# A change to a kernel

A Trainium2 kernel in raw Bass. Each change is traced through the code before it is run; then its result is given, and at the end why.

## The inputs

From the reference program:

~~~python
D_MODEL = 1024
BATCH = 1
SEQ = 512
DEPTH = 1
D_MIX = D_MODEL
ATTN_QK_DIM = 32
ATTN_V_DIM = 2 * ATTN_QK_DIM
N_ATTN_HEADS = (D_MIX // 2) // ATTN_V_DIM
W_ATTN_QK = N_ATTN_HEADS * 2 * ATTN_QK_DIM
W_ATTN = N_ATTN_HEADS * ATTN_V_DIM
ROT_DIM = ATTN_QK_DIM // 4
ROPE_THETA = 500000.0
Q_BLOCK = 128
POS_OFFSET_MAX = 1024
S5_GROUP_CH = 16
S5_STATE = 64
W_S5 = D_MIX - W_ATTN
S5_GROUPS = W_S5 // S5_GROUP_CH
S5_MIN_STEP = 1e-3
S5_MAX_STEP = 1e-1
D_IN_PROJ = 2 * W_ATTN_QK + W_ATTN + W_S5
N_EXPERTS = 32
TOP_K = 4
D_FF = D_MODEL
SWIGLU_ALPHA = 1.702
SWIGLU_LIMIT = 7.0
MOE_BLOCK = 128
RMS_EPS = 1e-6
kernel_name = "hybrid_diffattn_s5_moe_block"
~~~

The reference program's inputs, by name, type and shape:

~~~text
x: float32 [1, 512, 1024]
c: float32 [1, 1024]
positions: int32 [1, 512]
ada_w: float32 [1, 1024, 6144]
ada_b: float32 [1, 6144]
norm1_w: float32 [1, 1024]
w_in: float32 [1, 1024, 2048]
q_norm_w: float32 [1, 32]
k_norm_w: float32 [1, 32]
lambda_q1: float32 [1, 32]
lambda_k1: float32 [1, 32]
lambda_q2: float32 [1, 32]
lambda_k2: float32 [1, 32]
subln_w: float32 [1, 64]
s5_lambda_re: float32 [1, 2, 32, 64]
s5_lambda_im: float32 [1, 2, 32, 64]
s5_log_step: float32 [1, 2, 32]
s5_b_re: float32 [1, 2, 32, 64, 16]
s5_b_im: float32 [1, 2, 32, 64, 16]
s5_cmat_re: float32 [1, 2, 32, 16, 64]
s5_cmat_im: float32 [1, 2, 32, 16, 64]
s5_d: float32 [1, 512]
s5_glu_w: float32 [1, 512, 512]
s5_glu_b: float32 [1, 512]
s5_out_norm_w: float32 [1, 512]
w_out: float32 [1, 1024, 1024]
norm2_w: float32 [1, 1024]
router_w: float32 [1, 1024, 32]
router_b: float32 [1, 32]
mlp1_w: float32 [1, 32, 1024, 2048]
mlp1_b: float32 [1, 32, 2048]
mlp2_w: float32 [1, 32, 1024, 1024]
mlp2_b: float32 [1, 32, 1024]
~~~

## The kernel

This version passes the check below. Parts that the changes do not touch are left out, as marked.

~~~python
import math
from contextlib import ExitStack
import numpy as np
import concourse.bass as bass
from concourse import mybir
F32 = mybir.dt.float32
F32R = mybir.dt.float32r
BF16 = mybir.dt.bfloat16
I32 = mybir.dt.int32
U32 = mybir.dt.uint32
ALU = mybir.AluOpType
ACT = mybir.ActivationFunctionType
AX = mybir.AxisListType
P = 128
KIB = 1024
S, D = 512, 1024
KT = D // P
NT = S // P
HEADS, QK, DV = 8, 32, 64
ROT_HALF = 4
ROPE_THETA = 500000.0
STEPS = 8
POOL_LAGS = (4, 5, 6, 7, 8)
CHUNKS = S // STEPS
GC, NG, NP = 16, 32, 64
DG = 2 * NG
E, TOPK, FF = 32, 4, 1024
MAXB = S * TOPK // P + E
EPS = 1e-6
LAMBDA_INIT = 0.8 - 0.6 * math.exp(0.0)
C1, C2 = 6.28125, 0.0019350051879882812
C3 = 2 * math.pi - C1 - C2
GELU_A, GELU_B = 2 * math.sqrt(2 / math.pi), 0.044715
ADA_CHUNKS = 6 * D // 512
U_CHUNK, Q_CHUNK, K_CHUNK, V_CHUNK = range(ADA_CHUNKS, ADA_CHUNKS + 4)
RING = 3
W1C, W2C = 16, 8
WCH = W1C + W2C
SPLIT = 6
POOL_LOW = (8, 13, 18, 23)
DVE_LOW = tuple(c for c in range(WCH) if c not in POOL_LOW)
UNUSED = 4096.0
SBUF0 = 16512
def bc(ap, axis, n, shape):
    return ap.unsqueeze(axis).to_broadcast(shape)
class Chain:
    def __init__(self, eng, sem):
        self.eng, self.sem, self.n = eng, sem, 0
    def __call__(self, ins):
        self.n += 1
        ins.then_inc(self.sem, 1)
        self.eng.wait_ge(self.sem, self.n)
    def free(self, ins):
        self.n += 1
        ins.then_inc(self.sem, 1)
    def sync(self):
        self.eng.wait_ge(self.sem, self.n)
def program(nc, I, out, stage=99):
    ctx = ExitStack()
    def at(name, kib, shape, dt=F32):
        return nc.alloc_sbuf_tensor_at(name, shape, dt, offset=SBUF0 + int(kib * KIB))
    def sem(name):
        return ctx.enter_context(nc.semaphore(name))
    with ctx:
        A, B, C, DD, EE, FV = 0, 64, 96, 132, 156, 172
        G = 196
# ... lines 67 to 87 left out
        Y = at("s5_y", A, [P, NG, CHUNKS])
# ... lines 89 to 98 left out
        outM = at("out_ops", C, [P, DG, STEPS + 1, GC])
        mod = at("modulation", DD, [P, 6, D])
        uT = at("u_T", DD, [P, 4, S])
        U = at("u_chunks", DD, [P, NG, CHUNKS])
        P2 = at("p2", EE, [P, GC, DG])
        Q2 = at("q2", EE + 4, [P, GC, DG])
        CP = at("cp", EE + 8, [P, DG, GC])
        CQ = at("cq", EE + 12, [P, DG, GC])
        BB = at("b_nat", FV, [DG, 3, NP * GC])
        tB = at("tmp_b", FV, [P, 1024])
        CC = at("c_nat", FV + 12, [P, 8, 3, NP])
        PW = at("powers", FV + 18, [P, 2, STEPS + 1, DG])
        t1 = at("tmp_1", FV + 22.5, [P, 1024])
        quad = at("quad", FV + 26.5, [DG, 4, 2, NP])
        AF = at("a_f", FV + 28.5, [P, 4, DG])
        lam_t = at("lam_tiles", FV + 22.5, [DG, 16, NP])
        kpad = at("kpad", FV, [GC, NG // 2, 15, GC])
        ccol = at("c_col", FV + 29.5, [P, 4, KT])
        lam_in = at("lam_in", FV + 29.625, [P, 4, QK])
        lam_w = at("lam_w", FV + 30.125, [P, 2, QK])
        posi = at("pos_i", FV + 30.5, [P, NT], I32)
        rope_t = at("rope_tmp", FV + 30.5625, [P, 8, NT, ROT_HALF])
        rope_i = at("rope_int", FV + 31.0625, [P, 64], I32)
        lstep = at("log_step", FV + 31.3125, [DG, 2])
        n1w = at("norm1_w", FV + 16, [P, D])
        pool_tmp = at("tmp_pool", FV + 4, [P, DG, GC])
        hT = at("h_T", EE, [P, KT, S])
        catT = at("cat_T", EE, [P, 8, S])
        qkT = at("qk_T", FV, [P, 2, 4, S])
        vv = at("v", FV + 16, [P, NT, 512])
        xt = at("x_tile", G, [P, 2, D])
        stg = at("qk_stage", G, [P, 2, 512])
        sqb = at("qk_square", G + 4, [P, 2, 512])
        ee = at("probs", G, [P, 2, 2, 512])
# ... lines 133 to 141 left out
        def pack(name, shape, dt=F32):
            t = at(name, packed[0], shape, dt)
            packed[0] += -(-int(np.prod(shape[1:])) * (2 if dt == BF16 else 4) // 32) / 32
            assert packed[0] <= DD
            return t
# ... lines 147 to 194 left out
        def raw(c):
            return w1[:, c, :] if c < W1C else w2[:, c - W1C, :]
        bank = [ctx.enter_context(nc.psum_tensor(f"bank{i}", [P, 512], F32)) for i in range(8)]
        dram = {n: nc.dram_tensor(n, sh, F32, kind="Internal").ap() for n, sh in {
# ... lines 199 to 220 left out
        xv = I["x"][0].rearrange("(j i) d -> i j d", i=STEPS)
        ov = out[0].rearrange("(j i) d -> i j d", i=STEPS)
        def ada_bank(n):
            return (0, 1, 3, 4, 5, 6, 7)[n % 7]
        def low_ready(c, b):
            mine, name = (POOL_LOW, "lo_pool") if c in POOL_LOW else (DVE_LOW, "lo_dve")
            return s[name], b * len(mine) + (mine.index(c) + 1)
        @block.sync
        def _(sp):
# ... lines 230 to 238 left out
            def dense(n):
                if n - RING >= ADA_CHUNKS:
                    sp.wait_ge(s["u_mm"], 4)
                elif n >= RING:
                    sp.wait_ge(s["ada_mm"], n - RING + 1)
                src = ada_v[:, :, n * 512:(n + 1) * 512] if n < ADA_CHUNKS else \
                    win_v[:, :, w_in_at[n] * 512:(w_in_at[n] + 1) * 512]
                sp.dma_start(ring[:, n % RING], src).then_inc(ring_sem[n % RING], 16)
            for n in range(V_CHUNK):
                dense(n)
                if n == 0:
                    sp.dma_start(mod[:].rearrange("p a d -> p (a d)"),
                                 I["ada_b"][0].partition_broadcast(P)).then_inc(s["adab_loaded"], 16)
            for half in range(2):
                sp.wait_ge(s["k_ev"], 8 * (half + 1))
                if half == 0:
                    sp.wait_ge(s["ada_mm"], ADA_CHUNKS)
                gsl = slice(half * NG // 2, (half + 1) * NG // 2)
                for i in range(STEPS):
                    sp.dma_start(toep[i * GC:(i + 1) * GC, gsl, :].rearrange("p g (a c) -> p g a c", c=GC),
                                 kpad[:, :, 7 - i:15 - i, :]).then_inc(s["kp_half"], 16)
                if half == 0:
                    sp.wait_ge(s["kp_half"], 16 * STEPS)
            sp.wait_ge(s["inraw_ready"], 1)
            sp.wait_ge(s["outm_ready"], 2)
            sp.dma_start(n1w[:], I["norm1_w"][0].partition_broadcast(P)).then_inc(s["n1w_loaded"], 16)
            for t in range(NT):
                if t >= 2:
                    sp.wait_ge(s["h_tr"], t - 1)
                for k in range(2):
                    sp.dma_start(xt[64 * k:64 * k + 64, t % 2, :], xv[2 * t + k]).then_inc(s[f"x_loaded{t % 2}"], 16)
            dense(V_CHUNK)
            sp.wait_ge(s["u_ev"], 4)
            sp.dma_start(dram["u_rows"].rearrange("(t p) n -> p t n", p=P), uT[:]).then_inc(s["u_stored"], 16)
            sp.wait_ge(s["u_stored"], 16)
            u_v = dram["u_rows"].rearrange("(g c) (i j) -> i c g j", c=GC, i=STEPS)
            for i in range(STEPS):
                sp.dma_start(U[i * GC:(i + 1) * GC], u_v[i]).then_inc(s["u_loaded"], 16)
            if stage < 3:
                sp.wait_ge(s["u_loaded"], 128)
# ... lines 279 to 289 left out
            for i in range(STEPS):
                sp.dma_start(y_v[i], Y[i * GC:(i + 1) * GC]).then_inc(s["y_stored"], 16)
            sp.wait_ge(s["y_stored"], 128)
            sp.dma_start(yT[:], dram["y_rows"].rearrange("(t p) n -> p t n", p=P)).then_inc(s["y_loaded"], 16)
            sp.dma_start(n2w[:], I["norm2_w"][0].partition_broadcast(P)).then_inc(s["n2w_loaded"], 16)
            sp.dma_start(rw[:], I["router_w"][0].rearrange("(k p) n -> p k n", p=P)).then_inc(s["rw_loaded"], 16)
            sp.dma_start(rb[:], I["router_b"][0].partition_broadcast(P)).then_inc(s["rw_loaded"], 16)
            sp.wait_ge(s["pv_mm"], NT * HEADS)
            for q in range(3):
# ... lines 299 to 303 left out
            for t in range(NT):
                if t >= 2:
                    sp.wait_ge(s["x1_ready"], t - 1)
                for k in range(2):
                    sp.dma_start(xr[64 * k:64 * k + 64, t % 2, :], xv[2 * t + k]).then_inc(s[f"xr_loaded{t % 2}"], 16)
                sp.wait_ge(s["x1_ready"], t + 1)
                sp.dma_start(dram["x1_rows"][t * P:(t + 1) * P, :], x1[:, t % 2, :]).then_inc(s[f"x1_stored{t % 2}"], 16)
# ... lines 311 to 324 left out
            def weights(chunks, n):
                e = sp.value_load(load_expert[0:1, bass.ds(n, 1)], min_val=0, max_val=E - 1)
                first = isinstance(n, int) and n == 0
                if not first:
                    last_block = sp.value_load(load_after[0:1, bass.ds(n, 1)], min_val=0, max_val=MAXB - 1)
                for c in chunks:
                    if not first:
                        sp.wait_ge(*low_ready(c, last_block))
                    half, k = c // KT, c % KT
                    src = I["mlp1_w"][0, bass.ds(e, 1), k * P:(k + 1) * P, half * 1024:half * 1024 + 1024] \
                        if c < W1C else I["mlp2_w"][0, bass.ds(e, 1), k * P:(k + 1) * P, :]
                    sp.dma_start(raw(c), src.rearrange("e p n -> (e p) n")).then_inc(w_loaded[c // 2], 16)
# ... lines 337 to 354 left out
        def _(pool):
# ... lines 356 to 369 left out
            ch.sync()
            pool.dma_start(qkw[:, 0], I["q_norm_w"][0].partition_broadcast(P)).then_inc(s["param_loaded"], 16)
            pool.dma_start(qkw[:, 1], I["k_norm_w"][0].partition_broadcast(P)).then_inc(s["param_loaded"], 16)
            pool.dma_start(subw[:], I["subln_w"][0].partition_broadcast(P)).then_inc(s["param_loaded"], 16)
            for i in range(STEPS):
                pool.dma_start(dcol[i * GC:(i + 1) * GC, :], I["s5_d"][0].rearrange("(g c) -> c g", c=GC)).then_inc(s["param_loaded"], 16)
            pool.dma_start(glub[:], I["s5_glu_b"][0].rearrange("(t p) -> p t", p=P)).then_inc(s["param_loaded"], 16)
            pool.dma_start(outw[:], I["s5_out_norm_w"][0].rearrange("(t p) -> p t", p=P)).then_inc(s["param_loaded"], 16)
            pool.wait_ge(s["sg_ready"], 1)
            pool.wait_ge(s["cq_ready"], 2)
            pool.wait_ge(s["act"], 2)
            for l in POOL_LAGS:
                for di, pwr in ((0, l), (1, 8 - l)):
                    g = slice(di * NG, di * NG + NG)
                    pr, pi = (bc(PW[:, q, pwr, g], 2, GC, [P, NG, GC]) for q in range(2))
                    ch(pool.tensor_tensor(outM[:, g, l, :], CP[:, g, :], pr, ALU.mult))
                    ch(pool.tensor_tensor(pool_tmp[:, g, :], CQ[:, g, :], pi, ALU.mult))
                ch(pool.tensor_tensor(outM[:, :, l, :], outM[:, :, l, :], pool_tmp[:], ALU.add))
            pool.nop().then_inc(s["outm_ready"], 1)
            if stage < 4:
                return
            pool.wait_ge(s["s_mm"], 2 * DG // 8)
            def cmul(dst, x, y, n):
                X = [psq[:, q, x:x + n, :] for q in range(2)]
                Yb = [bc(psq[:, q, y, :], 1, n, [P, n, DG]) for q in range(2)]
                T = scan_w[:, 0:n * DG].rearrange("p (n g) -> p n g", g=DG)
                O = [psq[:, q, dst:dst + n, :] for q in range(2)]
                ch(pool.tensor_tensor(O[0], X[0], Yb[0], ALU.mult))
                ch(pool.tensor_tensor(T, X[1], Yb[1], ALU.mult))
                ch(pool.tensor_tensor(O[0], O[0], T, ALU.subtract))
                ch(pool.tensor_tensor(O[1], X[0], Yb[1], ALU.mult))
                ch(pool.tensor_tensor(T, X[1], Yb[0], ALU.mult))
                ch(pool.tensor_tensor(O[1], O[1], T, ALU.add))
# ... lines 403 to 409 left out
            def view(T, di):
                return T[:, di * NG:(di + 1) * NG, :].rearrange("p g (c m) -> p g c m", m=8)
            def step(x1n, x2n, x1p, x2p, are, aim, sub, shape, keep2=True):
                T = [scan_t[:, q, 0:int(np.prod(shape))].rearrange("p (g c) -> p g c", g=NG) for q in range(4)]
# ... lines 414 to 425 left out
            for di, order, back in dirs:
                V1, V2 = view(S1, di), view(S2, di)
                gs_ = slice(di * NG, (di + 1) * NG)
                def pw(q, k, n):
                    return bc(psq[:, q, k, gs_], 2, n, [P, NG, n])
# ... lines 431 to 437 left out
                for m in range(7) if di == 0 else range(7, 0, -1):
# ... lines 439 to 441 left out
                    step(V1[:, :, dst, m], None, V1[:, :, src, end], V2[:, :, src, end],
                         pw(0, k, 7), pw(1, k, 7), None, [NG, 7], keep2=False)
                pool.nop().then_inc(s["scan_done"], 1)
            if stage < 5:
                return
# ... lines 447 to 473 left out
            pool.iota(iotab[:], pattern=[[1, P]], base=0, channel_multiplier=0,
                      allow_small_or_imprecise_dtypes=True).then_inc(s["bias_ready"], 1)
            if stage < 7:
                return
# ... lines 478 to 482 left out
            def low(c, b):
                pool.wait_ge(s["hi_done"], b * WCH + (c + 1))
                hi, lo = w_split[c % SPLIT]
                pool.tensor_tensor(out=lo[:], in0=raw(c), in1=hi[:].bitcast(F32), op=ALU.subtract).then_inc(s["lo_pool"], 1)
            def gather(first):
                pool.wait_ge(s["idx_ready"], first)
                pool.sem_inc(s["pool"], 1)
                pool.indirect_dma_start(out=xs[:], out_offset=None, in_=dram["h2_rows"],
                                        in_offset=bass.IndirectOffsetOnAxis(ap=idx[:, 0:1], axis=0),
                                        bounds_check=last_token).then_inc(s["xs_loaded"], 16)
            gather(1)
            pool.dma_start(ysb[:, 0:E], dram["h2_rows"][0:P, 0:E]).then_inc(s["y2_stored"], 16)
            with pool.Fori(0, n_blocks) as b:
# ... lines 496 to 509 left out
                pool.indirect_dma_start(out=dram["ys_rows"], in_=ysb[:], in_offset=None,
                                        out_offset=bass.IndirectOffsetOnAxis(ap=idx[:, 2:3], axis=0),
                                        bounds_check=last_row, oob_is_err=False).then_inc(s["y2_stored"], 16)
        @block.scalar
        def _(act):
            ch = Chain(act, s["act"])
            act.dma_start(ccol[:, 0, :], I["c"][0].rearrange("(t p) -> p t", p=P)).then_inc(s["c_loaded"], 16)
            for k, n in enumerate(("lambda_q1", "lambda_q2", "lambda_k1", "lambda_k2")):
                act.dma_start(lam_in[:, k], I[n][0].partition_broadcast(P)).then_inc(s["misc_loaded"], 16)
            pos_v = I["positions"][0].rearrange("(j t h) -> h j t", t=NT, h=2)
            for k in range(2):
                act.dma_start(posi[64 * k:64 * k + 64, :], pos_v[k]).then_inc(s["misc_loaded"], 16)
            act.wait_ge(s["c_loaded"], 16)
            act.activation(ccol[:, 1, :], ccol[:, 0, :], ACT.Sigmoid).then_inc(s["lam_e"], 1)
            act.wait_ge(s["ident_ready"], 1)
            act.wait_ge(s["pool"], 7)
# ... lines 526 to 533 left out
            for b in range(2):
                act.activation(P2[:].rearrange("p c g -> p (c g)")[:, 512 * b:512 * b + 512], bank[4 + b][:], ACT.Identity).then_inc(s["bx_ready"], 1)
                act.activation(Q2[:].rearrange("p c g -> p (c g)")[:, 512 * b:512 * b + 512], bank[6 + b][:], ACT.Identity,
                               scale=sgn[:, 0:1]).then_inc(s["bx_ready"], 1)
            act.wait_ge(s["lam_loaded"], 48)
            ch(act.activation(lstep[:, 1:2], lstep[:, 0:1], ACT.Exp))
            act.activation(lam_t[:, 2, :], lam_t[:, 0, :], ACT.Exp, scale=lstep[:, 1:2]).then_inc(s["act_lam"], 1)
            act.wait_ge(s["act_trig"], 1)
            act.activation(lam_t[:, 4:6, :], lam_t[:, 4:6, :], ACT.Sin).then_inc(s["lam_e"], 1)
            act.wait_ge(s["af_psum"], 1)
            act.activation(AF[:].rearrange("p a g -> p (a g)"), bank[2][:, 0:4 * DG], ACT.Identity).then_inc(s["af_ready"], 1)
            act.wait_ge(s["act_rope"], 1)
            act.activation(lamv[:, 2:4], lamv[:, 0:2], ACT.Exp).then_inc(s["act_lam"], 1)
            act.wait_ge(s["act_rope"], 2)
            act.activation(cs[:].rearrange("p a t k -> p (a t k)"), rope_t[:, 0:2].rearrange("p a t k -> p (a t k)"),
                           ACT.Sin).then_inc(s["lam_e"], 1)
            for n in range(DG // 4):
                act.wait_ge(s["in_tr"], n + 1)
                act.activation(inT[:, 4 * n:4 * n + 4, :].rearrange("p g m -> p (g m)"), bank[2 + n % 4][:], ACT.Identity).then_inc(s["in_done"], 1)
            for n in range(NG // 2):
                act.wait_ge(s["k_mm"], n + 1)
                if n == 8:
                    act.wait_ge(s["kp_half"], 16 * STEPS)
                act.activation(kpad[:, 2 * (n % 8):2 * (n % 8) + 2].rearrange("p g a c -> p (g a c)"),
                               bank[6 + n % 2][0:GC, 0:480], ACT.Identity).then_inc(s["k_ev"], 1)
            for t in range(NT):
                act.wait_ge(s[f"x_loaded{t % 2}"], 32 * (t // 2 + 1))
                if t:
                    act.wait_ge(s["rs1"], t)
                for k in range(2):
                    ch.free(act.activation(bank[6 + k][:], xt[:, t % 2, 512 * k:512 * k + 512], ACT.Square,
                                           accum_out=sq_s[:, k:k + 1]))
                ch.sync()
                act.nop().then_inc(s["sq1"], 1)
                act.wait_ge(s["m_sq"], t + 1)
                act.activation(sq_s[:, 3:4], sq_s[:, 2:3], ACT.Sqrt, scale=1.0 / D, bias=sgn[:, 2:3]).then_inc(s["sq1"], 1)
                act.wait_ge(s["h_tr"], t + 1)
                for k in range(2):
                    act.activation(hT[:, 4 * k:4 * k + 4, t * P:(t + 1) * P],
                                   bank[2 * (t % 2) + k][:].rearrange("p (k n) -> p k n", n=P), ACT.Identity).then_inc(s["h_ev"], 1)
            for n in range(4):
                act.wait_ge(s["u_mm"], n + 1)
                act.activation(uT[:, n, :], bank[n][:], ACT.Identity).then_inc(s["u_ev"], 1)
            if stage < 3:
                return
            def qk_rms(n):
                bk = bank[4 + n] if n < 4 else bank[n - 4]
                act.wait_ge(s["q_mm"], n + 1)
                if n >= 2:
                    act.wait_ge(s["q_ss"], n - 1)
                act.activation(sqb[:, n % 2, :], bk[:], ACT.Square).then_inc(s["q_sq"], 1)
                act.wait_ge(s["q_ss"], n + 1)
                act.activation(qk_s[:, 1, :], qk_s[:, 0, :], ACT.Sqrt, scale=1.0 / QK, bias=sgn[:, 2:3]).then_inc(s["q_rt"], 1)
            def qk_out(n):
                act.wait_ge(s["q_tr"], n + 1)
                bk = bank[4 + n] if n < 4 else bank[n - 4]
                act.activation(qkT[:, n // 4, :, (n % 4) * P:(n % 4) * P + P],
                               bk[:].rearrange("p (b n) -> p b n", n=P), ACT.Identity).then_inc(s["q_ev"], 1)
            def scan_inputs(n):
                for k in range(2):
                    act.wait_ge(s["s_mm"], 2 * n + k + 1)
                    act.activation((S1, S2)[k][:, 8 * n:8 * n + 8, :].rearrange("p g j -> p (g j)"),
                                   bank[4 + 2 * (n % 2) + k][:], ACT.Identity).then_inc(s["s_ev"], 1)
            for n in range(8):
                qk_rms(n)
                if n >= 4:
                    scan_inputs(2 * n - 8)
                    scan_inputs(2 * n - 7)
                qk_out(n)
            for n in range(4):
                act.wait_ge(s["q_mm"], 8 + n + 1)
                act.activation(vv[:, n, :], bank[4 + n][:], ACT.Identity).then_inc(s["v_ev"], 1)
            if stage < 4:
                return
            scale = QK ** -0.5
            act.wait_ge(s["q_ev"], 8)
            act.wait_ge(s["pool"], 12)
            def q_masked(t, m):
                act.activation(qm[:, t % 2, m], qkT[:, 0, :, t * P:(t + 1) * P], ACT.Identity,
                               scale=strip[:, m:m + 1]).then_inc(s["qm_ready"], 1)
            for m in range(4):
                q_masked(0, m)
            def probs_out(m):
                act.wait_ge(s["a_tr"], m + 1)
                if m >= 2:
                    act.wait_ge(s["pv_mm"], m - 1)
                act.activation(aT[:, m % 2].rearrange("p k q -> p (k q)"), bank[4 + m % 2][:],
                               ACT.Identity).then_inc(s["a_ev"], 1)
            for n in range(NT * HEADS):
                t, h = n // HEADS, n % HEADS
# ... lines 624 to 643 left out
            for n in range(4):
                act.wait_ge(s["y_mm"], n + 1)
                act.activation(Y[:, 8 * n:8 * n + 8, :].rearrange("p g j -> p (g j)"), bank[n][:], ACT.Identity).then_inc(s["y_ev"], 1)
            act.wait_ge(s["y_gp"], 1)
            act.activation(S2[:, 0:NG, :], S2[:, 0:NG, :], ACT.Sigmoid, scale=GELU_A).then_inc(s["y_sig"], 1)
# ... lines 649 to 653 left out
            for n in range(4):
                act.wait_ge(s["s_act"], n + 1)
                act.activation(sqT[:, n, :], sT[:, n, :], ACT.Square).then_inc(s["s_sq"], 1)
            act.wait_ge(s["n_mm"], 1)
            act.activation(gluw[:, 0, :], bank[0][:], ACT.Sqrt, scale=1.0 / 512, bias=sgn[:, 2:3]).then_inc(s["n_rt"], 1)
            if stage < 6:
                return
            for t in range(NT):
# ... lines 662 to 670 left out
                ch.sync()
                act.nop().then_inc(s["o_sq"], 1)
                act.wait_ge(s["m_rt"], t + 1)
                act.activation(sq_s[:, 11:12], sq_s[:, 10:11], ACT.Sqrt, scale=1.0 / D, bias=sgn[:, 2:3]).then_inc(s["o_sq"], 1)
                act.wait_ge(s["h2_tr"], t + 1)
                for k in range(2):
                    act.activation(h2T[:, 4 * k:4 * k + 4, :].rearrange("p k n -> p (k n)"), bank[4 + k][:],
                                   ACT.Identity).then_inc(s["h2_ev"], 1)
                act.wait_ge(s["lg_ready"], t + 1)
                act.activation(gat[:, t, :], mx8[:, 0:TOPK], ACT.Exp, bias=gs[:, 2:3], accum_out=gs[:, 0:1]).then_inc(s["g_exp"], 1)
# ... lines 681 to 688 left out
            def loaded(b):
                return act.value_load(block_load[0:1, bass.ds(b, 1)], min_val=32, max_val=32 * (E + 1))
            def high(chunks, b, w_in, first=False):
                for c in chunks:
                    if c % 2 == 0 or c == chunks[0]:
                        act.wait_ge(w_loaded[c // 2], w_in)
                    if not first:
                        act.wait_ge(w_used, b * WCH + (c + 1 - SPLIT))
                    act.activation(w_split[c % SPLIT][0][:], raw(c), ACT.Identity).then_inc(s["hi_done"], 1)
            def x_out(k, b2):
                act.wait_ge(s["xs_tr"], b2 + (k + 1))
                act.activation(xT[0][:, 4 * k:4 * k + 4, :].rearrange("p k n -> p (k n)"), bank[7 - k][:],
                               ACT.Identity).then_inc(s["xs_ev"], 1)
            def gate(k, b2):
                act.wait_ge(s["g_min"], b2 + (k + 1))
                act.activation(glu[:, 1 + k, :] if k == 0 else lin[:, 2, :], glu[:, 0, :] if k == 0 else glu[:, 2, :],
                               ACT.Sigmoid, scale=1.702).then_inc(s["g_sg"], 1)
            def act_out(k, b2):
                act.wait_ge(s["act_tr"], b2 + (k + 1))
                act.activation(actT[0][:, 4 * k:4 * k + 4, :].rearrange("p k n -> p (k n)"), bank[6 + k][:],
                               ACT.Identity).then_inc(s["act_ev"], 1)
            high(range(SPLIT), 0, 32, first=True)
            x_out(0, 0)
# ... lines 712 to 731 left out
        def _(dve):
            ch = Chain(dve, s["dve"])
            def tt(o, a, b_, op):
                return dve.tensor_tensor(o, a, b_, op)
# ... lines 736 to 753 left out
            L = [lam_t[:, k, :] for k in range(16)]
# ... lines 755 to 779 left out
            def ada_out(n):
                dve.wait_ge(s["ada_mm"], n + 1)
                tt(modf[:, n * 512:(n + 1) * 512], bank[ada_bank(n)][:], modf[:, n * 512:(n + 1) * 512],
                   ALU.add).then_inc(s["ada_ev"], 1)
# ... lines 784 to 789 left out
            def cmul(dst, x, y, n):
                X = [PW[:, q, x:x + n, :] for q in range(2)]
                Yb = [bc(PW[:, q, y, :], 1, n, [P, n, DG]) for q in range(2)]
                T = t1[:, 0:n * DG].rearrange("p (n g) -> p n g", g=DG)
                O = [PW[:, q, dst:dst + n, :] for q in range(2)]
                ch.free(tt(O[0], X[0], Yb[0], ALU.mult))
                ch(tt(T, X[1], Yb[1], ALU.mult))
                ch(tt(O[0], O[0], T, ALU.subtract))
                ch.free(tt(O[1], X[0], Yb[1], ALU.mult))
                ch(tt(T, X[1], Yb[0], ALU.mult))
                ch(tt(O[1], O[1], T, ALU.add))
# ... lines 801 to 813 left out
            def flat(k):
                return rope_t[:, k].rearrange("p t k -> p (t k)")
# ... lines 816 to 831 left out
            TG = t1[:].rearrange("p (g c) -> p g c", c=GC)
            TH = tB[:].rearrange("p (g c) -> p g c", c=GC)
# ... lines 834 to 876 left out
            for n in range(8):
# ... lines 878 to 886 left out
                X = stg[:, n % 2, :].rearrange("p (g d) -> p g d", d=QK)
                NGP = 2 * HEADS
# ... lines 889 to 892 left out
                R = sqb[:, n % 2, 0:256].rearrange("p (q g k) -> p q g k", q=4, k=ROT_HALF)
# ... lines 894 to 904 left out
            def o_norm(t):
# ... lines 906 to 916 left out
                O = o_n[:, 0, :].rearrange("p (h d) -> p h d", d=DV)
# ... lines 918 to 947 left out
            T = S2[:, 0:NG, :]
# ... lines 949 to 998 left out
            R = [rt[:, k, :] for k in range(8)]
# ... lines 1000 to 1047 left out
            def slots(v):
                tt(ohs[:], bc(iotab[:], 1, NT * TOPK, [P, NT * TOPK, P]), bc(dslot[:], 2, P, [P, NT * TOPK, P]),
                   ALU.is_equal).then_inc(s["oh_ready"], 1)
                dve.wait_ge(s["oh_ready"], v)
                dve.tensor_scalar(iotab[:], iotab[:], float(P), None, ALU.add).then_inc(s["d_ready"], 1)
            def rows(v):
                dve.wait_ge(s["idx_mm"], v)
                dve.tensor_reduce(idf[:, 0:1], bank[6][:, 0:2], AX.X, ALU.add).then_inc(s["idx_sum"], 1)
                dve.tensor_reduce(idf[:, 1:2], bank[6][:, 0:4], AX.X, ALU.add).then_inc(s["idx_sum"], 1)
                dve.wait_ge(s["idx_sum"], v * 2)
                dve.tensor_scalar(idx[:, 0:1], idf[:, 0:1], 1 / TOPK, None, ALU.mult).then_inc(s["idx_ready"], 1)
            def rows_out():
                dve.tensor_scalar(idx[:, 1:2], idf[:, 1:2], UNUSED, None, ALU.add).then_inc(s["idx_ready"], 1)
            def select(b):
                dve.tensor_copy(selb[:], eye96[:, bass.ds(b, 1)].to_broadcast([96, P])).then_inc(s["sel_ready"], 1)
            def low(chunks, b, first=False):
                for c in chunks:
                    if c in POOL_LOW:
                        continue
                    dve.wait_ge(s["hi_done"], c + 1 if first else b * WCH + (c + 1))
                    hi, lo = w_split[c % SPLIT]
                    tt(lo[:], raw(c), hi[:].bitcast(F32), ALU.subtract).then_inc(s["lo_dve"], 1)
            def x_low(k, b2):
                dve.wait_ge(s["xs_ev"], b2 + (k + 1))
                part = [x[:, 4 * k:4 * k + 4, :].rearrange("p k n -> p (k n)") for x in xT]
                tt(part[1], bank[7 - k][:], part[0].bitcast(F32), ALU.subtract).then_inc(s["x_lo"], 1)
            def act_low(k, b2):
                dve.wait_ge(s["act_ev"], b2 + (k + 1))
                part = [x[:, 4 * k:4 * k + 4, :].rearrange("p k n -> p (k n)") for x in actT]
                tt(part[1], bank[6 + k][:], part[0].bitcast(F32), ALU.subtract).then_inc(s["act_lo"], 1)
            def gate_parts(k):
                z = [bank[2 * k][:].rearrange("p (f two) -> p two f", two=2),
                     bank[2 * k + 1][:].rearrange("p (f two) -> p two f", two=2)]
                return z, glu[:, 0, :] if k == 0 else glu[:, 2, :], lin[:, k, :], glu[:, 1, :] if k == 0 else lin[:, 2, :]
            def gate_min(k, b):
                z, g, l, sg = gate_parts(k)
                dve.wait_ge(w_used, b * WCH + KT * (k + 1))
                for q in range(2):
                    dve.tensor_scalar(g[:, 256 * q:256 * q + 256], z[q][:, 0, :], 7.0, None, ALU.min).then_inc(s["l_a"], 1)
                dve.wait_ge(s["l_a"], b * 8 + (4 * k + 2))
                dve.nop().then_inc(s["g_min"], 1)
            def gated(k, b):
                z, g, l, sg = gate_parts(k)
                for q in range(2):
                    dve.tensor_scalar(l[:, 256 * q:256 * q + 256], z[q][:, 1, :], 7.0, -7.0, ALU.min,
                                      ALU.max).then_inc(s["l_a"], 1)
                dve.wait_ge(s["l_a"], b * 8 + (4 * k + 4))
                dve.scalar_tensor_tensor(l, l, 1.0, g, ALU.add, ALU.mult).then_inc(s["l_b"], 1)
                dve.wait_ge(s["l_b"], b * 2 + (k + 1))
                dve.wait_ge(s["g_sg"], b * 2 + (k + 1))
                tt(l, l, sg, ALU.mult).then_inc(s["act_ready"], 1)
# ... lines 1099 to 1143 left out
        def _(pe):
# ... lines 1145 to 1158 left out
            last.then_inc(s["pe_prep"], 1)
            def ada(n):
                pe.wait_ge(ring_sem[n % RING], 16 * (n // RING + 1))
                if n >= 7:
                    pe.wait_ge(s["ada_ev"], n - 6)
                for k in range(KT):
                    last = mm(bank[ada_bank(n)][:], cbc[:, k, :], ring[:, n % RING, k, :], start=(k == 0), stop=(k == KT - 1))
                last.then_inc(s["ada_mm"], 1)
            pe.wait_ge(s["cbc_ready"], 1)
            pe.wait_ge(s["cq_ready"], 2)
            pe.wait_ge(s["act"], 2)
            ada(0)
            ada(1)
            pe.wait_ge(s["bx_ready"], 4)
            for n in range(2, 4):
                ada(n)
            pe.wait_ge(s["quad_ready"], 1)
            for q in range(4):
                last = tr(bank[2][:, q * DG:(q + 1) * DG], quad[:, q].rearrange("p a b -> p (a b)"), ident[0:DG, 0:DG])
            last.then_inc(s["af_psum"], 1)
            pe.wait_ge(s["af_ready"], 1)
            for n in range(4, ADA_CHUNKS):
                ada(n)
            pe.wait_ge(s["inraw_ready"], 1)
            pe.wait_ge(s["ada_ev"], ADA_CHUNKS)
            for n in range(DG // 4):
                if n >= 4:
                    pe.wait_ge(s["in_done"], n - 3)
                for g in range(4):
                    last = tr(bank[2 + n % 4][:, g * P:(g + 1) * P], inT[:, 4 * n + g, :], ident[:])
                last.then_inc(s["in_tr"], 1)
            pe.wait_ge(s["outm_ready"], 2)
            for n in range(NG // 2):
                if n >= 2:
                    pe.wait_ge(s["k_ev"], n - 1)
                for q in range(2):
                    g = 2 * n + q
                    o = q * 240
                    mm(bank[6 + n % 2][0:GC, o + 112:o + 240], P2[:, :, g],
                       outM[:, g, 0:STEPS, :].rearrange("p l c -> p (l c)"), start=(q == 0), stop=False, skip_group_check=True)
                    last = mm(bank[6 + n % 2][0:GC, o:o + P], P2[:, :, NG + g],
                              outM[:, NG + g, 1:STEPS + 1, :].rearrange("p l c -> p (l c)"), start=False, stop=(q == 1),
                              skip_group_check=True)
                last.then_inc(s["k_mm"], 1)
            pe.wait_ge(s["ada_ev"], ADA_CHUNKS)
            pe.wait_ge(s["in_done"], DG // 4)
            for t in range(NT):
                pe.wait_ge(s["h_ready"], t + 1)
                if t >= 2:
                    pe.wait_ge(s["h_ev"], 2 * (t - 1))
                for k in range(KT):
                    last = tr(bank[2 * (t % 2) + k // 4][:, (k % 4) * P:(k % 4) * P + P], xt[:, t % 2, k * P:(k + 1) * P], ident[:])
                last.then_inc(s["h_tr"], 1)
            pe.wait_ge(s["h_ev"], 2 * NT)
            pe.wait_ge(ring_sem[U_CHUNK % RING], 16 * (U_CHUNK // RING + 1))
            for n in range(4):
                for k in range(KT):
                    last = mm(bank[n][:], ring[:, U_CHUNK % RING, k, n * P:(n + 1) * P], hT[:, k, :],
                              start=(k == 0), stop=(k == KT - 1))
                last.then_inc(s["u_mm"], 1)
            if stage < 3:
                return
            def proj(c, t, bk):
                if t == 0:
                    pe.wait_ge(ring_sem[c % RING], 16 * (c // RING + 1))
                for k in range(KT):
                    last = mm(bk[:], hT[:, k, t * P:(t + 1) * P], ring[:, c % RING, k, :], start=(k == 0), stop=(k == KT - 1))
                last.then_inc(s["q_mm"], 1)
            def qk_tr(n):
                bk = bank[4 + n] if n < 4 else bank[n - 4]
                pe.wait_ge(s["q_n"], n + 1)
                for b in range(4):
                    last = tr(bk[:, b * P:(b + 1) * P], stg[:, n % 2, b * P:(b + 1) * P], ident[:])
                last.then_inc(s["q_tr"], 1)
            pe.wait_ge(s["k_ev"], NG // 2)
            pe.wait_ge(s["sq1"], 2 * NT)
            def chunk_inputs(n):
# ... lines 1236 to 1253 left out
            pe.wait_ge(s["q_ev"], 4)
            pe.wait_ge(s["u_loaded"], 16 * STEPS)
            for n in range(DG // 8):
                chunk_inputs(n)
# ... lines 1258 to 1266 left out
            def scores(n):
                t, h = n // HEADS, n % HEADS
                if n >= 2:
                    pe.wait_ge(s["sc_exp"], 2 * (n - 1))
                if h == 0:
                    pe.wait_ge(s["qm_ready"], 4 * (t + 1))
                for c in range(2):
                    g = 2 * h + c
                    mm(bank[2 * (n % 2) + c][:], qm[:, t % 2, g % 4, g // 4, :], qkT[:, 1, g // 4, :],
                       start=True, stop=True).then_inc(s["sc_mm"], 1)
            def values(n):
                t, h = n // HEADS, n % HEADS
                pe.wait_ge(s["a_ev"], n + 1)
                if h == 0 and t:
                    pe.wait_ge(s["o_copied"], t)
                for k in range(NT):
                    last = mm(bank[6][:, h * DV:(h + 1) * DV], aT[:, n % 2, k, :], vv[:, k, h * DV:(h + 1) * DV],
                              start=(k == 0), stop=(k == NT - 1))
                last.then_inc(s["pv_mm"], 1)
            def o_tr(t):
                pe.wait_ge(s["o_n"], t + 1)
                if t:
                    pe.wait_ge(s["o_ev"], t)
                for k in range(4):
                    last = tr(bank[7][:, k * P:(k + 1) * P], o_n[:, 0, k * P:(k + 1) * P], ident[:])
                last.then_inc(s["o_tr"], 1)
# ... lines 1293 to 1310 left out
            pe.wait_ge(s["scan_done"], 2)
            pe.wait_ge(s["kp_half"], 32 * STEPS)
            pe.wait_ge(s["sc_exp"], 2 * NT * HEADS)
            for n in range(4):
# ... lines 1315 to 1340 left out
            def mix(t):
                if t >= 2:
                    pe.wait_ge(s["x1_ready"], t - 1)
                for k in range(2):
                    for c in range(KT):
                        last = mm(bank[2 * (t % 2) + k][:], catT[:, c, t * P:(t + 1) * P],
                                  wout[:, c, 512 * k:512 * k + 512], start=(c == 0), stop=(c == KT - 1))
                last.then_inc(s["mix_mm"], 1)
# ... lines 1349 to 1382 left out
            def rows(v):
                pe.wait_ge(s["oh_ready"], v)
                for q in range(NT * TOPK):
                    last = mm(bank[6][:, 0:4], ohs[:, q, :], tokid[:, q, :], start=(q == 0), stop=(q == NT * TOPK - 1))
                last.then_inc(s["idx_mm"], 1)
            def split_mm(banks, x, c, w, stop, x_low_ready=None):
                for i, j in ((0, 0), (0, 1), (1, 0)):
                    if i == 1 and x_low_ready is not None:
                        pe.wait_ge(*x_low_ready)
                    for q in range(2):
                        last = mm(banks[q][:], x[i][:, c, :], w[j][:, 512 * q:512 * q + 512], start=False, stop=(stop and i == 1))
                last.then_inc(w_used, 1)
            def x_turn(k, v):
                pe.wait_ge(s["xs_loaded"], v * 16)
                for c in range(4):
                    last = tr(bank[7 - k][:, c * P:(c + 1) * P], xs[:, (4 * k + c) * P:(4 * k + c + 1) * P], ident[:])
                last.then_inc(s["xs_tr"], 1)
            def up(k, b):
                if k == 0:
                    pe.wait_ge(s["sel_ready"], b + 1)
                for q in range(2):
                    mm(bank[2 * k + q][:], selb[:], bcat[:, (2 * k + q) * 512:(2 * k + q + 1) * 512], start=True, stop=False)
                for c in range(KT * k, KT * k + KT):
                    if c == 4:
                        rows(b + 2)
                    pe.wait_ge(*low_ready(c, b))
                    split_mm(bank[2 * k:2 * k + 2], xT, c % KT, w_split[c % SPLIT], c % KT == KT - 1)
            def act_turn(k, b):
                pe.wait_ge(s["act_ready"], b * 2 + (k + 1))
                if k == 0:
                    pe.wait_ge(s["idx_ready"], b * 2 + 4)
                else:
                    pe.wait_ge(s["x_lo"], b * 2 + 3)
                for c in range(4):
                    last = tr(bank[6 + k][:, c * P:(c + 1) * P], lin[:, k, c * P:(c + 1) * P], ident[:])
                last.then_inc(s["act_tr"], 1)
            def down(k, b):
                if k == 0:
                    pe.wait_ge(s["y2_ev"], b * 2 + 2)
                    for q in range(2):
                        mm(bank[4 + q][:], selb[:], bcat[:, 2048 + 512 * q:2560 + 512 * q], start=True, stop=False)
                pe.wait_ge(s["act_ev"], b * 2 + (k + 1))
                for c in range(W1C + 4 * k, W1C + 4 * k + 4):
                    pe.wait_ge(*low_ready(c, b))
                    split_mm(bank[4:6], actT, c - W1C, w_split[c % SPLIT], c == WCH - 1,
                             (s["act_lo"], b * 2 + (k + 1)) if c % 4 == 0 else None)
# ... lines 1429 to 1442 left out
def o_norm_act(act, ch, s, bank, o_n, att_s, qk_s, sgn, catT, t):
    act.wait_ge(s["o_ss"], t + 1)
    act.activation(qk_s[:, 1, 0:8], qk_s[:, 0, 0:8], ACT.Sqrt, scale=1.0 / DV, bias=sgn[:, 2:3]).then_inc(s["o_rt"], 1)
    act.wait_ge(s["o_tr"], t + 1)
    act.activation(catT[:, 0:4, t * P:(t + 1) * P], bank[7][:].rearrange("p (k n) -> p k n", n=P),
                   ACT.Identity).then_inc(s["o_ev"], 1)
NAMES = ["x", "c", "positions", "ada_w", "ada_b", "norm1_w", "w_in", "q_norm_w", "k_norm_w", "lambda_q1", "lambda_k1",
# ... lines 1450 to 1452 left out
def kernel(**inputs):
    from concourse import bacc
    from concourse.bass_utils import run_bass_kernel_spmd
    nc = bacc.Bacc("TRN2", target_bir_lowering=False, num_devices=1)
    arrays = {n: np.ascontiguousarray(inputs[n]) for n in NAMES}
    params = {n: nc.dram_tensor(n, a.shape, mybir.dt.from_np(a.dtype), kind="ExternalInput").ap()
              for n, a in arrays.items()}
    out = nc.dram_tensor("out", (1, S, D), F32, kind="ExternalOutput").ap()
    program(nc, params, out)
    r = run_bass_kernel_spmd(nc, [arrays], core_ids=[0])
    return r.results[0]["out"]
~~~

## The check

Each version is built for the chip and then run in the instruction-level simulator with its race detector on. The run must end, and the outputs must be finite and agree with the reference within bounds. A version can fail by a data race, a semaphore race, a deadlock, NaN or inf, wrong values, a read of memory that it has not written, or a refusal by the build. The simulator fills memory that was never written with NaN and refuses most reads of bytes that still belong to an earlier tile.

## Change 1, to the kernel above

~~~diff
--- before.py
+++ after.py
@@ -120,7 +120,8 @@
         rope_t = at("rope_tmp", FV + 30.5625, [P, 8, NT, ROT_HALF])
         rope_i = at("rope_int", FV + 31.0625, [P, 64], I32)
         lstep = at("log_step", FV + 31.3125, [DG, 2])
-        n1w = at("norm1_w", FV + 16, [P, D])
+        n1w = at("norm1_w", FV + 15, [P, D])
+        BS = at("b_scaled", FV + 19, [P, GC, DG])
         pool_tmp = at("tmp_pool", FV + 4, [P, DG, GC])
         hT = at("h_T", EE, [P, KT, S])
         catT = at("cat_T", EE, [P, 8, S])
@@ -249,24 +250,29 @@
                 if n == 0:
                     sp.dma_start(mod[:].rearrange("p a d -> p (a d)"),
                                  I["ada_b"][0].partition_broadcast(P)).then_inc(s["adab_loaded"], 16)
-            for half in range(2):
+            sp.wait_ge(s["inraw_ready"], 1)
+            sp.wait_ge(s["outm_ready"], 2)
+            sp.wait_ge(s["lam_e"], 3)
+            sp.dma_start(n1w[:], I["norm1_w"][0].partition_broadcast(P)).then_inc(s["n1w_loaded"], 16)
+            def x_tile(t):
+                if t >= 2:
+                    sp.wait_ge(s["h_tr"], t - 1)
+                for k in range(2):
+                    sp.dma_start(xt[64 * k:64 * k + 64, t % 2, :], xv[2 * t + k]).then_inc(s[f"x_loaded{t % 2}"], 16)
+            def toeplitz(half):
                 sp.wait_ge(s["k_ev"], 8 * (half + 1))
-                if half == 0:
-                    sp.wait_ge(s["ada_mm"], ADA_CHUNKS)
                 gsl = slice(half * NG // 2, (half + 1) * NG // 2)
                 for i in range(STEPS):
                     sp.dma_start(toep[i * GC:(i + 1) * GC, gsl, :].rearrange("p g (a c) -> p g a c", c=GC),
                                  kpad[:, :, 7 - i:15 - i, :]).then_inc(s["kp_half"], 16)
                 if half == 0:
                     sp.wait_ge(s["kp_half"], 16 * STEPS)
-            sp.wait_ge(s["inraw_ready"], 1)
-            sp.wait_ge(s["outm_ready"], 2)
-            sp.dma_start(n1w[:], I["norm1_w"][0].partition_broadcast(P)).then_inc(s["n1w_loaded"], 16)
-            for t in range(NT):
-                if t >= 2:
-                    sp.wait_ge(s["h_tr"], t - 1)
-                for k in range(2):
-                    sp.dma_start(xt[64 * k:64 * k + 64, t % 2, :], xv[2 * t + k]).then_inc(s[f"x_loaded{t % 2}"], 16)
+            for t in range(3):
+                x_tile(t)
+            sp.wait_ge(s["ada_mm"], ADA_CHUNKS)
+            toeplitz(0)
+            x_tile(3)
+            toeplitz(1)
             dense(V_CHUNK)
             sp.wait_ge(s["u_ev"], 4)
             sp.dma_start(dram["u_rows"].rearrange("(t p) n -> p t n", p=P), uT[:]).then_inc(s["u_stored"], 16)
@@ -385,7 +391,8 @@
                     ch(pool.tensor_tensor(outM[:, g, l, :], CP[:, g, :], pr, ALU.mult))
                     ch(pool.tensor_tensor(pool_tmp[:, g, :], CQ[:, g, :], pi, ALU.mult))
                 ch(pool.tensor_tensor(outM[:, :, l, :], outM[:, :, l, :], pool_tmp[:], ALU.add))
-            pool.nop().then_inc(s["outm_ready"], 1)
+            pool.wait_ge(s["outm_ready"], 1)
+            pool.tensor_copy(BS[:], P2[:]).then_inc(s["outm_ready"], 1)
             if stage < 4:
                 return
             pool.wait_ge(s["s_mm"], 2 * DG // 8)
@@ -550,27 +557,43 @@
             for n in range(DG // 4):
                 act.wait_ge(s["in_tr"], n + 1)
                 act.activation(inT[:, 4 * n:4 * n + 4, :].rearrange("p g m -> p (g m)"), bank[2 + n % 4][:], ACT.Identity).then_inc(s["in_done"], 1)
-            for n in range(NG // 2):
-                act.wait_ge(s["k_mm"], n + 1)
-                if n == 8:
-                    act.wait_ge(s["kp_half"], 16 * STEPS)
-                act.activation(kpad[:, 2 * (n % 8):2 * (n % 8) + 2].rearrange("p g a c -> p (g a c)"),
-                               bank[6 + n % 2][0:GC, 0:480], ACT.Identity).then_inc(s["k_ev"], 1)
-            for t in range(NT):
+            def kernels(first):
+                for n in range(first, first + 4):
+                    act.wait_ge(s["k_mm"], n + 1)
+                    if n == 8:
+                        act.wait_ge(s["kp_half"], 16 * STEPS)
+                    act.activation(kpad[:, 2 * (n % 8):2 * (n % 8) + 2].rearrange("p g a c -> p (g a c)"),
+                                   bank[6 + n % 2][0:GC, 0:480], ACT.Identity).then_inc(s["k_ev"], 1)
+            def x_norm(t):
                 act.wait_ge(s[f"x_loaded{t % 2}"], 32 * (t // 2 + 1))
                 if t:
                     act.wait_ge(s["rs1"], t)
                 for k in range(2):
-                    ch.free(act.activation(bank[6 + k][:], xt[:, t % 2, 512 * k:512 * k + 512], ACT.Square,
+                    ch.free(act.activation(bank[4 + k][:], xt[:, t % 2, 512 * k:512 * k + 512], ACT.Square,
                                            accum_out=sq_s[:, k:k + 1]))
                 ch.sync()
                 act.nop().then_inc(s["sq1"], 1)
                 act.wait_ge(s["m_sq"], t + 1)
                 act.activation(sq_s[:, 3:4], sq_s[:, 2:3], ACT.Sqrt, scale=1.0 / D, bias=sgn[:, 2:3]).then_inc(s["sq1"], 1)
+            def h_out(t):
                 act.wait_ge(s["h_tr"], t + 1)
                 for k in range(2):
                     act.activation(hT[:, 4 * k:4 * k + 4, t * P:(t + 1) * P],
                                    bank[2 * (t % 2) + k][:].rearrange("p (k n) -> p k n", n=P), ACT.Identity).then_inc(s["h_ev"], 1)
+            act.wait_ge(s["in_done"], DG // 4)
+            x_norm(0)
+            kernels(0)
+            x_norm(1)
+            act.wait_ge(s["outm_ready"], 2)
+            h_out(0)
+            kernels(4)
+            x_norm(2)
+            h_out(1)
+            x_norm(3)
+            h_out(2)
+            kernels(8)
+            h_out(3)
+            kernels(12)
             for n in range(4):
                 act.wait_ge(s["u_mm"], n + 1)
                 act.activation(uT[:, n, :], bank[n][:], ACT.Identity).then_inc(s["u_ev"], 1)
@@ -1168,16 +1191,13 @@
             pe.wait_ge(s["cq_ready"], 2)
             pe.wait_ge(s["act"], 2)
             ada(0)
-            ada(1)
-            pe.wait_ge(s["bx_ready"], 4)
-            for n in range(2, 4):
-                ada(n)
             pe.wait_ge(s["quad_ready"], 1)
             for q in range(4):
                 last = tr(bank[2][:, q * DG:(q + 1) * DG], quad[:, q].rearrange("p a b -> p (a b)"), ident[0:DG, 0:DG])
             last.then_inc(s["af_psum"], 1)
-            pe.wait_ge(s["af_ready"], 1)
-            for n in range(4, ADA_CHUNKS):
+            ada(1)
+            pe.wait_ge(s["bx_ready"], 4)
+            for n in range(2, ADA_CHUNKS):
                 ada(n)
             pe.wait_ge(s["inraw_ready"], 1)
             pe.wait_ge(s["ada_ev"], ADA_CHUNKS)
@@ -1188,27 +1208,35 @@
                     last = tr(bank[2 + n % 4][:, g * P:(g + 1) * P], inT[:, 4 * n + g, :], ident[:])
                 last.then_inc(s["in_tr"], 1)
             pe.wait_ge(s["outm_ready"], 2)
-            for n in range(NG // 2):
-                if n >= 2:
-                    pe.wait_ge(s["k_ev"], n - 1)
-                for q in range(2):
-                    g = 2 * n + q
-                    o = q * 240
-                    mm(bank[6 + n % 2][0:GC, o + 112:o + 240], P2[:, :, g],
-                       outM[:, g, 0:STEPS, :].rearrange("p l c -> p (l c)"), start=(q == 0), stop=False, skip_group_check=True)
-                    last = mm(bank[6 + n % 2][0:GC, o:o + P], P2[:, :, NG + g],
-                              outM[:, NG + g, 1:STEPS + 1, :].rearrange("p l c -> p (l c)"), start=False, stop=(q == 1),
-                              skip_group_check=True)
-                last.then_inc(s["k_mm"], 1)
-            pe.wait_ge(s["ada_ev"], ADA_CHUNKS)
-            pe.wait_ge(s["in_done"], DG // 4)
-            for t in range(NT):
+            def kernels(first):
+                for n in range(first, first + 4):
+                    if n >= 2:
+                        pe.wait_ge(s["k_ev"], n - 1)
+                    for q in range(2):
+                        g = 2 * n + q
+                        o = q * 240
+                        mm(bank[6 + n % 2][0:GC, o + 112:o + 240], BS[:, :, g],
+                           outM[:, g, 0:STEPS, :].rearrange("p l c -> p (l c)"), start=(q == 0), stop=False, skip_group_check=True)
+                        last = mm(bank[6 + n % 2][0:GC, o:o + P], BS[:, :, NG + g],
+                                  outM[:, NG + g, 1:STEPS + 1, :].rearrange("p l c -> p (l c)"), start=False, stop=(q == 1),
+                                  skip_group_check=True)
+                    last.then_inc(s["k_mm"], 1)
+            def h_turn(t):
                 pe.wait_ge(s["h_ready"], t + 1)
                 if t >= 2:
                     pe.wait_ge(s["h_ev"], 2 * (t - 1))
                 for k in range(KT):
                     last = tr(bank[2 * (t % 2) + k // 4][:, (k % 4) * P:(k % 4) * P + P], xt[:, t % 2, k * P:(k + 1) * P], ident[:])
                 last.then_inc(s["h_tr"], 1)
+            kernels(0)
+            pe.wait_ge(s["in_done"], DG // 4)
+            h_turn(0)
+            kernels(4)
+            h_turn(1)
+            h_turn(2)
+            kernels(8)
+            h_turn(3)
+            kernels(12)
             pe.wait_ge(s["h_ev"], 2 * NT)
             pe.wait_ge(ring_sem[U_CHUNK % RING], 16 * (U_CHUNK // RING + 1))
             for n in range(4):
~~~

### Trace

1. Hunks in order.
- Layout: `n1w` moves from FV+16 to FV+15; new `BS` [P,16,64] fp32 at FV+19.
- SP: `n1w` and x tiles 0 to 2 load before the Toeplitz copies, and tile 3 between the halves. A wait `lam_e` 3 is added; `ada_mm` 12 moves.
- Pool: the nop becomes `wait_ge(outm_ready, 1)` and a copy P2 to `BS` carrying the increment.
- ACT: kernel evacuation and the norm loop interleave; Square scratch moves from banks 6/7 to 4/5.
- PE, first: the `quad` transposes move after `ada(0)`; the `af_ready` wait goes.
- PE, second: kernels read `BS`, interleaved with `h_turn`; a repeated `ada_ev` wait goes.

2. Layout in KiB from FV. `kpad` is 16·15·16·4 = 15360 bytes, so 0 to 15. `n1w` is 15 to 19 and `BS` 19 to 23: these three abut exactly. `n1w` covers the end of `CC` (12 to 18) and the start of `PW` (18 to 22.5). `BS` covers the rest of `PW` and the first 0.5 of `t1`/`lam_t` (22.5 to 26.5). `xt` at G is 24 to 32, clear of `BS`. Later `qkT` (0 to 16) and `vv` (16 to 24) cover all three. No total grows.

3. Does the Pool copy overwrite live `PW` or `t1`? Pool's own reads are chained and finished. Pool then waits `outm_ready` 1, and since its own increment comes after, that 1 is DVE's. DVE's use after that increment is left out. The old `n1w` DMA behind `outm_ready` 2 already overwrote PW bytes 18 to 20, and `xt` overwrote `t1`; the part from 20 to 22.5 is new. No printed line reads it afterwards: Pool's scan uses `psq`.

4. Is P2 final at the copy? Its ACT writes carry `bx_ready`, and the old kernels read it after `inraw_ready` 1 and `outm_ready` 2. Pool lacks `inraw_ready`, but both come from DVE, whose input-operator and output-operator order is left out. PE consumes the input operators first, before it waits for `outm_ready`. Nothing printed contradicts input operators first.

5. Does PE see a complete `BS`? `outm_ready` 2 can only be reached with the copy's completion increment, which is attached to the copy itself. GpSimd reads and writes SBUF only, and the copy keeps each partition in place. The matmul slice `BS[:, :, g]` has the same shape and strides as the P2 slice.

6. Early `hT` writes at EE..EE+16 cover P2, Q2, CP and CQ. First write: `h_out(0)`, after ACT's `outm_ready` 2 and `h_tr` 1. Pool's P2, CP and CQ reads are over by then, and PE no longer reads P2. This is why `BS` exists, and `h_out(0)` stands behind the right wait.

7. Early x loads. `xt` covers `quad`, `AF`, `ccol`, `lam_in`, `posi`, `rope_t` and `lstep`. ACT's last use there is the Sin from `rope_t`, its third printed `lam_e` increment (Sigmoid, Sin, Sin), and SP waits 3. DVE wrote the rope values before `act_rope` 2. The quad transposes precede `af_psum`, on which AF depends. The added wait replaces the order that `k_ev` used to give.

8. Could the new PE order around `quad` hang? PE now waits `quad_ready` with `ada_mm` at 1, formerly 4. If DVE ran `ada_out(1)` before signalling quad, it would hang. `ada_out` is defined after the `L` section and just before `cmul`, so its calls come after the discretisation section; the `quad_ready` line itself is left out. SP's dense(3) needs only `ada_mm` 1. ACT's bx reads need no later PE work.

9. Bank 2. `ada_bank` never gives 2, so ada writes do not touch AF's source. The next PE write to bank 2 is `in_tr` n=0, after `inraw_ready`, whose operators derive from powers of AF; DVE must have seen `af_ready`. Banks 4 to 7 stay guarded by `bx_ready` 4, ahead of `ada(3)` on bank 4.

10. PSUM in the interleave. Kernels use 6/7, Squares 4/5, h tiles 0/1 and 2/3. ACT waits `in_done` 16 before Square on 4/5, so PE's transposes there are read out. PE waits `in_done` 16 before `h_turn(1)` reaches 2/3. `h_turn(2)` waits `h_ev` 2, `h_turn(3)` waits 4. Projections into 4 to 7 wait `k_ev` 16 and `sq1` 8. No bank is shared unordered.

11. Run the loops.
- SP loads x0 and x1. ACT does x_norm(0), then kernels 0 to 3 against PE's first four, then x_norm(1). PE does h_turn(0), giving `h_tr` 1; h_out(0) gives `h_ev` 2, kernels 4 to 7 give `k_ev` 8.
- Middle: x_tile(2) needs `h_tr` 1. toeplitz(0) needs `k_ev` 8, already met, and waits `kp_half` 128. x_tile(3) needs `h_tr` 2, from h_turn(1). x_norm(2) needs x0 at 64, supplied. h_turn(2) needs `h_ev` 2, then h_out(1), x_norm(3) and h_out(2) run.
- Last: kernels 8 needs `kp_half` 128, met; h_turn(3) needs `h_ev` 4; kernels 12 give `k_ev` 16; toeplitz(1) follows, then PE sees `h_ev` 8.
No cycle among the printed waits. The `outm_ready` wait on ACT comes after SP has already needed it.

12. Does DVE wait for all of `kp_half` before the norm loop? That would now hang, since half 1 needs x tile 3. Those DVE lines are left out; no printed DVE line shows such a wait.

13. `kpad` against `qkT`: toeplitz(1) now reads later. ACT's `qk_out` has no printed `kp_half` wait, and DMA queue order does not complete in order (the Trainium skill's DMA page). The old order equally needed an explicit wait for these reads, since `x_loaded` did not cover them; it can only lie in the omitted PE or DVE lines, and an absolute count of 256 there still holds. This is a residual risk.

14. `dense(V_CHUNK)`, n=15, still waits `u_mm` 4. The moved `ada_mm` 12 still precedes toeplitz(0). `n1w` readers finish through `h_ready` before any `qkT` write.

15. Weighing: no printed line leads to failure. The riskiest new access is `BS` over `PW`, closed by Pool's `wait_ge(outm_ready, 1)`; next come the omitted DVE order around quad and the `kpad` reads. The forecast is a pass.

Verdict before the run: it passes the check (chance of passing: 75 in 100).

### Result

The version failed with a data race.

~~~text
RaceCondition: Single-core race (core 0)
WRITE(qk_T_109) without proper synchronization with prior op READ(kpad_96) that updates kp_half to 144, but this WRITE only waited on kp_half >= 128. The prior op is SDMA packets on HWDGE queue of SP (qSPDynamicHW) engines 0,1,2,3,4,5,6,7,8,9,10,11,12,13,14,15 (#42 on engine 0).
Prior Instruction I-249 :  SP DMACopy wait:S[k_ev]>=16 out=[dt.float32@toeplitz_64_set+2048:[[4096, 16], [128, 16], [1, 128]]] in=[dt.float32@kpad_96_set+112:[[3840, 16], [240, 16], [1, 128]]] queue=qSPDynamicHW mode=Copy oob_is_err=True cce_op=AluOpType.bypass single_packet=False ant_dge_precooked=False  update:S[kp_half]+=16
Current Instruction I-1836 : ACT Activation wait:S[q_tr]>=1 out=[dt.float32@qk_T_109_set:[[4096, 128], [512, 4], [1, 128]]] in=[dt.float32@bank4_set:[[512, 128], [1, 512]], 0, 1, 0] func=ActivationFunctionType.Identity  update:S[q_ev]++1
~~~

## Trying a fix

Step 13 found this. Activation I-1836 is `qk_out(0)`, waiting `q_tr` 1; SP copy I-249 is the first of `toeplitz(1)`, raising `kp_half` to 144. ACT waited only 128. A repair must give ACT the full 32 * STEPS = 256 before its first `qkT` write.

~~~diff
--- before.py
+++ after.py
@@ -618,4 +618,5 @@
                     act.activation((S1, S2)[k][:, 8 * n:8 * n + 8, :].rearrange("p g j -> p (g j)"),
                                    bank[4 + 2 * (n % 2) + k][:], ACT.Identity).then_inc(s["s_ev"], 1)
+            act.wait_ge(s["kp_half"], 32 * STEPS)
             for n in range(8):
                 qk_rms(n)
~~~

Two halves of eight copies, 16 each, give exactly 256, so every `kpad` read ends before ACT writes `qkT`. No cycle arises: `toeplitz(1)` needs `k_ev` 16, which ACT supplies in `kernels(12)` before the new wait. No memory is added. The risk is another order lost when x tile 3 moved ahead of `toeplitz(1)`, through a left-out DVE or PE line, or a hidden race over `BS`; a pass remains the likelier outcome. Chance of passing: 83 in 100.

The patched version passed the check.

The run confirms that ACT's wait for 256 ends the race and hangs nothing in the simulator; no chip ran the patched version. It cures the fault with slightly more order than needed: `qk_rms(0)` touches neither `kpad` nor `qkT`, yet now cannot overlap the second half's reads. The wait could stand just before `qk_out(0)`. Nor must a repair use the count of 256, as was said before the run: a wait for the full count of a DMA that SP issues after `toeplitz(1)` on every ring that reads `kpad` would order those reads too. The rest of the change is kept.

## Why change 1 failed

Within one ring, which is one queue of one DMA engine, a later packet's write comes after an earlier packet's read. The Trainium skill's DMA page gives this as the guarantee that earlier descriptors have finished reading when a later one completes.

The program before the change rested on it. SP issued both halves ahead of all x tiles on one queue, and ACT waited for every `x_loaded`. By the DMA page's rule for the engine count, 64-partition x loads and 16-partition `kpad` copies both use all 16 engines, so the x loads covered each ring that read `kpad`.

The change puts `x_tile(3)` before `toeplitz(1)`. No DMA that ACT is shown to await before `qk_out(0)` follows those reads any more. On a chip. A late read would put projection data into `toep`; how often it would be late was not run.

The trace in hindsight. Step 13 reached the right pair of accesses and then dismissed it. It said the old order "equally needed an explicit wait for these reads, since `x_loaded` did not cover them", and inferred that such a wait sat in omitted lines.

That claim is false. It applied the page's warning about unordered writes to a buffer that was only being read. The detector then showed that no left-out wait ordered ACT's write after half 1.

The printed code showed the loss. After `toeplitz(1)` SP next issues `dense(V_CHUNK)`, the `u_rows` store and the U loads, and no printed wait ahead of `qk_out(0)` depends on any of them. PE's wait on `u_loaded` follows `q_ev` 4, and its 256 on `kp_half` comes later still. The `proj` calls are left out; the one for the V chunk is likely later too.

Step 15 ranked `BS` over `PW` as the riskiest access, and the patched version passed with it in place. Step 12's unseen DVE wait was not the cause. Step 3 also erred, without effect here: `xt` starts at FV+24, so it never covered the part of `t1` from 22.5 to 23 that `BS` takes, and the range that `BS` newly overwrites is 20 to 23. It also passed over 15 to 16, the part of `CC` that `n1w` newly covers.

To carry over. When DMAs on one queue are reordered, list the earlier DMA reads that a wait on a later DMA's semaphore covered silently. That cover holds only where the later DMA uses every ring that did the reads. Once the awaited DMA is issued first, a compute write that reuses bytes read by SP's or ACT's DMAs needs another order: a wait for the reads' own full count, or for a DMA still issued after them on all of their rings.
